# A change to a kernel

A Trainium2 kernel in Tile. Each change is traced through the code before it is run; then its result is given, and at the end why.

## The inputs

From the reference program:

~~~python
D_MODEL = 1024
BATCH = 1
SEQ = 1024
DEPTH = 1
DEC_BATCH = 8
DEC_SEQ = 4
PAST_LEN = 8192
PAGE_SIZE = 128
A_WIDTH = D_MODEL // 2
A_GROUPS = 4
A_GROUP_DIM = A_WIDTH // A_GROUPS
CHUNK = 128
B_HEADS = 8
HEAD_DIM = 64
B_WIDTH = B_HEADS * HEAD_DIM
KV_HEADS = 2
GQA = B_HEADS // KV_HEADS
BLOCK = 64
N_SELECT = 16
WINDOW = 512
CMP_HIDDEN = HEAD_DIM
N_KV_SLOTS = 6
N_PAGED_SLOTS = 4
QBLOCK = 128
D_FF = ((8 * D_MODEL // 3) + 127) // 128 * 128
CONV_W = 3
EPS = 1e-6
NEG = -1e30
FORCE_SCORE = 1e4
PAD_POS = -(2 ** 30)
KV_COLS = N_KV_SLOTS * KV_HEADS * HEAD_DIM
IN_COLS = 2 * A_WIDTH + B_WIDTH + KV_COLS + 3 * B_HEADS + 2 * D_MODEL
SPLIT_IDX = (2 * A_WIDTH, 2 * A_WIDTH + B_WIDTH, 2 * A_WIDTH + B_WIDTH + KV_COLS,
             2 * A_WIDTH + B_WIDTH + KV_COLS + 3 * B_HEADS)
kernel_name = "hybrid_gmlp_nsa_convffn_adaln_step"
~~~

The reference program's inputs, by name, type and shape:

~~~text
x_prompt: float32 [1, 1024, 1024]
x_sample: float32 [8, 4, 1024]
cache_kv: float32 [1, 640, 128, 4, 2, 64]
state_kv_win: float32 [1, 8, 512, 2, 2, 64]
state_ffn_conv: float32 [1, 8, 2, 5632]
page_table: int32 [8, 64]
c_prompt: float32 [1, 1024]
c_sample: float32 [8, 1024]
w_ada: float32 [1, 1024, 6144]
b_ada: float32 [1, 6144]
g_norm1: float32 [1, 1024]
w_in: float32 [1, 1024, 4376]
ln_v_g: float32 [1, 512]
ln_v_b: float32 [1, 512]
w_spatial: float32 [1, 4, 128, 128]
b_spatial: float32 [1, 4, 128]
cmp_pe: float32 [1, 2, 64, 64]
cmp_w1: float32 [1, 2, 64, 64, 64]
cmp_b1: float32 [1, 2, 64]
cmp_w2: float32 [1, 2, 64, 64]
cmp_b2: float32 [1, 2, 64]
w_branch_a: float32 [1, 512, 1024]
w_branch_b: float32 [1, 512, 1024]
w_out: float32 [1, 1024, 1024]
g_norm2: float32 [1, 1024]
w_up: float32 [1, 1024, 5632]
w_conv: float32 [1, 3, 5632]
b_conv: float32 [1, 5632]
w_down: float32 [1, 2816, 1024]
g_final: float32 [1024]
~~~

## The kernel

This version passes the check below. Parts that the changes do not touch are left out, as marked.

~~~python
# ... lines 1 to 4 stand in the diff
F32 = mybir.dt.float32
F32R = mybir.dt.float32r
BF = mybir.dt.bfloat16
I32 = mybir.dt.int32
AF = mybir.ActivationFunctionType
OP = mybir.AluOpType
AX = mybir.AxisListType
PSUM = bass.MemoryType.PSUM
R = 1056
NP = 1024
CH = ((0, 384), (384, 768), (768, 1056))
HR, HB = 528, 264
EPS = 1e-6
NEG = -1e30
AHEAD = 2
# ... lines 20 to 35 left out
            kw["bufs"] = bufs
        return self.pool.tile(shape, dt, **kw)
    def release(self):
        self.pool.release()
# ... lines 40 to 47 stand in the diff
    dram = TP(tc.alloc_tile_pool(name="dram", bufs=1, space=bass.MemoryType.DRAM))
    psum = TP(tc.alloc_tile_pool(name="psum", bufs=1, space=PSUM))
    def pA():
        return psum([128, 512], F32, "A", 3)
    def pT():
        return psum([128, 512], F32, "T", 2)
    def pO():
        return psum([128, 512], F32, "O", 1)
    def pU():
        return psum([128, 512], F32, "U", 2)
    C = new_pool("consts")
    C2 = new_pool("consts2", "right")
    S = new_pool("slots")
    NS = 24
    def slot(dt=F32):
        return S([128, R], dt, "S", NS)
    ident = C([128, 128])
    pool.memset(ident, 1.0)
    pool.affine_select(out=ident, in_=ident, pattern=[[-1, 128]], compare_op=OP.is_equal,
                       fill=0.0, base=0, channel_multiplier=1)
    identb = C2([128, 128], BF)
    dve.tensor_copy(identb, ident)
    ones = C([128, 1])
    pool.memset(ones, 1.0)
    maskb = C2([128, 256], BF)
# ... lines 73 to 77 left out
    rep = C2([128, 128])
# ... lines 79 to 82 left out
    cg4 = C2([128, 4])
# ... lines 84 to 86 left out
    cmp01 = C2([128, 8, 16], BF)
# ... lines 88 to 90 left out
    cmpadd = C2([128, 8, 16], BF)
# ... lines 92 to 112 left out
    grp = C2([128, 128])
# ... lines 114 to 116 left out
    new_win = C2([128, 2, 32], BF)
# ... lines 118 to 122 left out
    new_sel = C2([128, 8, 32], BF)
# ... lines 124 to 128 left out
    old_win = C2([128, 4])
# ... lines 130 to 135 left out
    bt_sel = C2([128, 2, 128])
# ... lines 137 to 149 left out
    W = new_pool("weights", "right")
# ... lines 151 to 179 left out
    WP = 524
    def ada_load(ch, raw, per, queue):
        tiles = []
        for p0 in range(0, 8, per):
            t = raw()
            queue.dma_start(t, A["w_ada"][ch][:, p0 * 512:(p0 + per) * 512])
            tiles.append(t)
        return tiles
    def ada_chunk(ch, tiles, per, own):
        ps = pU()
        for h in range(2):
            for g in range(4):
                k = 4 * h + g
                mm(ps[32 * g:32 * g + 32], sc[:, k], tiles[k // per][:, (k % per) * 512:(k % per + 1) * 512],
                   h == 0, h == 1)
        modev = own()
        copied = act.copy(modev, ps)
        pt = pT()
# ... lines 198 to 200 left out
        dve.tensor_tensor(mod[:, ch * 4:ch * 4 + 4], v[:, :, 0:9],
                          bada[:, ch * 4:ch * 4 + 4, None].to_broadcast([128, 4, 9]), op=OP.add)
# ... lines 203 to 208 left out
    def row_sums(pv, ts):
        w = ts[0].shape[1]
        for i in range(-(-w // 128)):
            n = min(128, w - 128 * i)
            for k, t in enumerate(ts):
                m = mm(pv[0:n, i:i + 1], t[:, 128 * i:128 * i + n], ones, k == 0, k == len(ts) - 1)
        return m
    def rstd_rows(acc, a, b, pv=None):
        w = b - a
        m1 = None
        if pv is None:
            pv = pT()
# ... lines 221 to 230 left out
        pr = pU()
        for i in range(nt):
            n = min(128, w - 128 * i)
            m2 = pe.transpose(pr[:, 128 * i:128 * i + n], y[0:n, i:i + 1].to_broadcast([n, 128]), ident[0:n, 0:n])
# ... lines 235 to 252 left out
    def split(t, hi, lo):
        act.copy(hi, t)
        dve.tensor_tensor(lo, t, hi.bitcast(F32), op=OP.subtract)
    RB = R0([128, R])
    def x_stats(c):
# ... lines 258 to 263 left out
        pv = pT()
        row_sums(pv, sq if c == 1 else sq[0:1])
        act.copy(RB[:, a:b], rstd_rows(None, a, b, pv)[0])
    def x_mult(c):
# ... lines 268 to 278 stand in the diff
        hi = W([128, WP], F32R, "hi", 4)[:, 0:n]
        lo = W([128, WP], F32R, "lo", 4)[:, 0:n]
        split(raw, hi, lo)
        return hi, lo
    def rows_weights(ch):
        return [wload(A["w_rows"][ch][:, p0 * 262:(p0 + 2) * 262], 524) for p0 in range(0, 8, 2)]
    x_load(1)
    x_load(2)
    half = lambda: slot()[:, 0:1024]
    early = {ch: ada_load(ch, half, 2, sync) for ch in (0, 2)}
    wr = rows_weights(2)
    early.update({ch: ada_load(ch, half, 2, sync) for ch in (1, 3)})
    for n, ch in enumerate((0, 2, 1, 3)):
# ... lines 292 to 294 left out
        ada_chunk(ch, early[ch], 2, lambda: slot()[:, 0:512])
    ptab = C2([8, 64], I32)
    act.dma_start(ptab, A["pt"])
    dve.tensor_scalar(ptab, ptab, 0, 639, op0=OP.max, op1=OP.min)
    w1s = [slot() for _ in range(4)]
    for i in range(4):
# ... lines 301 to 308 stand in the diff
    for h in range(2):
        act.dma_start(b2k[64 * h:64 * h + 64], A["b2"][0:64])
    b2v = C2([128, 2, 64])
# ... lines 312 to 315 left out
    hh = [slot(F32R) for _ in range(8)]
    hl = [slot(F32R) for _ in range(8)]
    def h_tile(k, a, b):
# ... lines 319 to 328 left out
        hi = act.copy(hh[k][:, a:b], t)
        return hi, (pool if k % 3 == 2 else dve).tensor_tensor(hl[k][:, a:b], t, hh[k][:, a:b].bitcast(F32),
                                                                 op=OP.subtract)
    def weights_t(src, K):
        hi, lo = [], []
        for p0 in range(0, K, 4):
            n = min(4, K - p0)
            a, b = wload(src[:, p0 * 128:(p0 + n) * 128], n * 128)
            for i in range(n):
                hi.append(a[:, i * 128:(i + 1) * 128])
                lo.append(b[:, i * 128:(i + 1) * 128])
        return hi, lo
    def products(w, xh, xl, a, b, evac, behind=()):
        ps = pA()[:, 0:b - a]
        K = len(xh)
        for k in reversed(range(K)):
            with ExitStack() as queue:
                for step, ins in behind:
                    if K - 1 - k >= step:
                        queue.enter_context(tc.issue_after(ins.ins))
# ... lines 349 to 354 left out
        for a, b in CH:
            products(w, xh, xl, a, b, evac)
    def after(t):
# ... lines 358 to 364 stand in the diff
            for i in range(2):
                hi.append(a[:, i * 262:(i + 1) * 262])
                lo.append(b[:, i * 262:(i + 1) * 262])
        banks = {}
# ... lines 369 to 382 stand in the diff
                    dve.tensor_copy(vn[tt][:, ch * 256:(ch + 1) * 256], ps[:, 0:256])
                else:
                    act.copy(vn[tt][:, ch * 256:(ch + 1) * 256], ps[:, 0:256])
                if ch == 1:
                    act.activation(vn[tt], vn[tt], AF.Gelu_apprx_tanh)
                continue
            rk = R1([128, 256], F32, "rk", 3)[0:n]
            act.copy(rk, ps[:, 0:256])
# ... lines 391 to 397 stand in the diff
                for be in range(2):
                    for dh in range(2):
                        (dve if dh else pool).tensor_copy(
                            xb[64 * dh:64 * dh + 64, :, :, 2 * tt + be, :].rearrange("p d s h -> p s h d"),
                            v[64 * be:64 * be + 64, :, :, dh, :])
    LATE = 9
    KC, VC = slot(), slot()
    kc_of = lambda b: KC[:, b * 128:(b + 1) * 128]
    vc_of = lambda b: VC[:, b * 128:(b + 1) * 128]
    def w1(d, s):
        return w1s[d // 8][:, (d % 8) * 128 + 64 * s:(d % 8) * 128 + 64 * s + 64]
    b1t = C2([128, 1])
    pages, starts, freed = ([], []), [], {}
    def load_pages(items, after=None, share=(1, 4, 6)):
        for n in range(0, len(items), 4):
            i = items[n][2]
            own = len(starts) % 8 in share
            queue, kind = (act, mybir.EngineType.Activation) if own else (sync, mybir.EngineType.SP)
# ... lines 416 to 420 left out
            with ExitStack() as order:
                if len(before) >= 2:
                    order.enter_context(tc.issue_after(before[-2].ins))
                if own and after is not None:
                    order.enter_context(tc.issue_after(after.ins))
                rs = load()
            for (dst, src, _), r in zip(items[n:n + 4], rs):
# ... lines 428 to 434 stand in the diff
        home = "b" if n >= LATE and n % 2 else "a"
        st = (R2B if home == "b" else PG)([128, 32, 256], F32, "st", 1)
        load_pages([(st[:, i], A["pcmp"], b * 64 + half * 32 + i) for i in range(32)], freed.get(home),
                   () if n == 5 else (1, 4, 6))
        paged[n] = st, home
    def compress(n):
        if n not in paged:
            compress_load(n)
        st, home = paged.pop(n)
# ... lines 444 to 467 stand in the diff
    xb = xc[:, :, :, 0:32].rearrange("p d s (n h) -> p d s n h", h=2)
    pool.tensor_copy(xc[:, :, :, 32], pec)
    for c in range(3):
        with behind(last):
            for k in range(8):
                last = h_tile(k, *CH[c])
        rows(2, [(tt, k) for h in (range(4), range(4, 8)) for tt in range(3 * c, 3 * c + 3) for k in h])
    R0.release()
    PG = new_pool("pages")
    with behind(last):
        wr = rows_weights(3)
    rows(3, [(tt, k) for tt in range(5) for k in range(8)])
    compress(0)
    kcb = C2([128, 2, 16])
    dve.memset(kcb, 0.0)
    vcb = C2([128, 4, 128])
    dve.memset(vcb, 0.0)
    ps = pU()
    for d in range(32):
        for s in range(2):
            mm(ps[64 * s:64 * s + 64, 0:33], w1(d, s), xc[:, d, s], d == 0, d == 31)
    dve.tensor_tensor(b1t, ps[:, 32:33], b1, op=OP.add)
    gp = R1([128, 32])
    act.activation(gp.rearrange("p (h n) -> p n h", h=2), ps[:, 0:32].rearrange("p (n h) -> p n h", h=2),
# ... lines 492 to 513 stand in the diff
    vn = [RV([128, 512]) for _ in range(8)] + [RV([32, 512])]
    lng = after(RV2([128, 512], F32, "sg", 2))
    lnb = after(RV2([128, 512], F32, "sg", 2))
    sync.dma_start(lng, bass.AP(tensor=A["ln"].tensor, offset=A["ln"].offset, ap=[[0, 128], [1, 512]]))
# ... lines 518 to 529 left out
        sync.dma_start(wsp4[4 * b:4 * b + 4], A["wspT"][0:4, :, 0:4])
    wsps = RV2([32, 4, 8, 4])
    for g in range(4):
        dve.tensor_tensor(wsps[:, g], wsp4[:, g, None, :].to_broadcast([32, 8, 4]),
                          tri32[0:32].rearrange("p (b t) -> p b t", t=4), op=OP.mult)
# ... lines 535 to 546 stand in the diff
        n = 128 if tt < 8 else 32
        st = RV2([128, 6], F32, "bn", 2)[0:n]
        dve.bn_stats(st, vn[tt])
        dve.bn_aggr(mv[0:n, tt], st)
    vv = C2([128, 9])
    dve.tensor_scalar(vv, mv[:, :, 1], EPS, None, op0=OP.add)
    y = newton_rsqrt(vv, 9)
    for tt in range(9):
        n = 128 if tt < 8 else 32
        dve.tensor_scalar(vn[tt], vn[tt], mv[0:n, tt, 0:1], y[0:n, tt:tt + 1],
                          op0=OP.subtract, op1=OP.mult)
        dve.tensor_tensor(vn[tt], vn[tt], lng[0:n], op=OP.mult)
        dve.tensor_tensor(vn[tt], vn[tt], lnb[0:n], op=OP.add)
# ... lines 560 to 564 left out
    sig_d = dram([16, 128, R])
    stored = []
    def merge_gate(j, sg):
        dense(A["w_t"][10 + j], 8, hh, hl,
              lambda a, b, ps, sg=sg: act.activation(sg[:, a:b], ps, AF.Tanh, scale=0.5))
        dve.tensor_scalar(sg, sg, 0.5, 0.5, op0=OP.mult, op1=OP.add)
        stored.append(pool.dma_start(sig_d[j], sg))
        return sg
    ya_d = dram([4, 128, R])
    for j in range(4):
        u = slot()
        dense(A["w_t"][j], 8, hh, hl,
              lambda a, b, ps, u=u: act.activation(u[:, a:b], ps, AF.Gelu_apprx_tanh))
        for s in range(3):
            w = 512 if s < 2 else 32
            ps = pT()
# ... lines 581 to 588 left out
                mm(ps[:, 0:32], vn[8][:, 128 * j:128 * j + 128], wsps[:, j].rearrange("p b t -> p (b t)"), True, True)
                dve.tensor_tensor(tmp[:, 0:32].rearrange("p (b t) -> p b t", t=4),
                                  ps[:, 0:32].rearrange("p (b t) -> p b t", t=4),
                                  bsp[:, j, None, 0:4].to_broadcast([128, 8, 4]), op=OP.add)
            uc = u[:, 512 * s:512 * s + w]
# ... lines 594 to 600 stand in the diff
    QB = C2([128, 8, 2, 4, 4])
    dve.memset(QB, 0.0)
    k_new = C2([128, 2, 32])
    def query(j):
        q = slot()
        dense(A["w_t"][4 + j], 8, hh, hl,
              lambda a, b, ps, t=q: act.mul(t[:, a:b], ps, 0.125))
        for h in range(2):
            dve.tensor_copy(QB[64 * h:64 * h + 64, :, h, :, j],
                            q[64 * h:64 * h + 64, NP:R].rearrange("p (b t) -> p b t", t=4))
        pool.dma_start(q_d[j], q)
    def key(j):
        kr = slot()
        dense(A["w_t"][8 + j], 8, hh, hl, lambda a, b, ps, t=kr: act.copy(t[:, a:b], ps))
        dve.tensor_copy(k_new[:, j], kr[:, NP:R])
# ... lines 616 to 619 left out
    GR = C2([128, 2, 3])
    GS = C2([128, 8])
    MB = C2([128, 8, 32])
    YCW = C2([128, 2, 128])
    def small(w, tag, bufs):
        return C2([128, w], F32, tag, bufs)
    def block_softmax(gr, bank):
        pt = bank()
# ... lines 628 to 634 left out
        ps = bank()
# ... lines 636 to 649 left out
        pt = bank()
        mm(pt[:, 0:4], rep, g4, True, True)
        dve.tensor_copy(GS[:, 4 * gr:4 * gr + 4], pt[:, 0:4])
        pt = bank()
# ... lines 654 to 667 left out
    def block_values(gr, bank, p, MA):
        pt = bank()
        pe.transpose(pt[:, 0:128], p, ident)
        pct = small(128, "pa", 3)
        act.copy(pct, pt[:, 0:128])
        pt = bank()
        for i in range(4):
            for c in range(4):
                mm(pt[32 * c:32 * c + 32, 32 * i:32 * i + 32], ident[:, 32 * i:32 * i + 32],
                   MA[:, 32 * c:32 * c + 32], True, True)
        dve.tensor_copy(MB[:, 4 * gr:4 * gr + 4], pt[:, 0:128].rearrange("p (b n) -> p b n", n=32))
        po = bank()
        for i in range(4):
            mm(po[32 * i:32 * i + 32, 0:128], pct[:, 32 * i:32 * i + 32], vc_of(4 * gr + i), True, True)
        oc = small(128, "pa", 3)
        dve.tensor_scalar(oc, po[:, 0:128], GR[:, gr, 0:1], None, op0=OP.mult)
        return oc
    def block_turn(gr, bank, oc):
        pt = bank()
        mm(pt[:, 0:128], oc, ident, True, True)
        dve.tensor_copy(YCW[:, gr], pt[:, 0:128])
    blocks = {}
    def block_part(gr, n, bank):
        if n == 0:
            blocks[gr] = block_softmax(gr, bank)
        elif n == 1:
            p, g4 = blocks[gr]
            blocks[gr] = p, block_choice(gr, bank, p, g4)
        elif n == 2:
            blocks[gr] = block_values(gr, bank, *blocks[gr])
        else:
            block_turn(gr, bank, blocks.pop(gr))
    fill = [lambda j=j: query(j) for j in range(4)] + [lambda j=j: key(j) for j in range(2)]
    fill += [lambda j=j: merge_gate(j, slot()) for j in range(16)]
    fill = iter(fill)
    R2B = new_pool("r2b")
    for n in range(9, 14):
        for k in range(4):
            next(fill)()
# ... lines 707 to 713 stand in the diff
        f()
    for b in range(8):
        pool.dma_start(A["o_wsv"][b][508:512], vs_new[4 * b:4 * b + 4, 128:256])
    W.release()
    KX = new_pool("kx", "right")
    R3 = new_pool("r3", "right")
    KH, KL = [], []
    def key_tiles(j, anchor):
        k0, k1 = slot(F32R), slot(F32R)
        l0, l1 = slot(F32R), KX([128, NP], F32R) if j else slot(F32R)
        kr = slot()
        if anchor is not None:
            dve.tensor_copy(kr[0:1, 0:1], anchor[0:1, R - 1:R])
        sync.dma_start(kr[:, 0:NP], A["o_k"][j][:, 0:NP])
        f = kr[:, 0:NP]
        for h, k, l in ((0, k0, l0), (1, k1, l1)):
            own, other = slice(64 * h, 64 * h + 64), slice(64 - 64 * h, 128 - 64 * h)
            act.copy(k[own, 0:NP], f[own])
# ... lines 732 to 734 left out
        KH.append((k0, k1))
        KL.append((l0, l1))
    def queries(i, l):
        c0 = 128 * i
        qs = slot(F32R)
        dve.tensor_copy(qs[0:1, 0:1], l[0:1, 0:1].bitcast(F32))
        for j in range(4):
            q = qt[j][:, c0:c0 + 128]
            for h in range(2):
                own, other = slice(64 * h, 64 * h + 64), slice(64 - 64 * h, 128 - 64 * h)
                c = (4 * h + j) * 128
                act.copy(qs[own, c:c + 128], q[own])
                dve.tensor_tensor(qs[other, c:c + 128], q[own], qs[own, c:c + 128].bitcast(F32), op=OP.subtract)
        return qs
    qt = [slot() for _ in range(4)]
# ... lines 750 to 753 left out
    VV = [slot(), slot()]
    for i in range(2):
        sync.dma_start(VV[i][:, 0:1024].rearrange("p (k c) -> p k c", c=256),
                       A["o_rows"][1][512 * i:512 * i + 512].rearrange("(k p) c -> p k c", p=128))
# ... lines 758 to 764 stand in the diff
    uses = []
    def page_buffer():
        n = len(uses)
        uses.append(None)
        assert n < 4 or uses[n - 4] is not None
        return n, R3S([128, 4, 4, 256], F32, f"st{n % 4}", 1), uses[n - 4] if n >= 4 else None
    YS = R3([128, 8, 32])
    near = {}
    def near_scores(gr):
        use, st, _ = page_buffer()
        st = st.rearrange("p a b c -> p (a b c)")
        wk = st[:, 0:2048].rearrange("p (b n) -> p b n", b=4)
        wv = st[:, 2048:4096].rearrange("p (b k c) -> p b k c", b=4, c=128)
# ... lines 778 to 780 left out
        ps = pU()
# ... lines 782 to 784 left out
        pt = pU()
        for i in range(4):
            mm(pt[32 * i:32 * i + 32, 0:32], QB[:, 4 * gr + i].rearrange("p h t g -> p (h t g)"), k_new[:, 1], True, True)
        s = R3([128, 544], F32, "su", 2)
# ... lines 789 to 791 left out
        nm = R3([128, 1], F32, "sm1", 8)
        dve.tensor_reduce(nm, s, axis=AX.X, op=OP.max, negate=True)
        su = R3([128, 1], F32, "sm1", 8)
# ... lines 795 to 797 left out
        near[gr] = use, wv, s
    def near_turn(gr):
        use, wv, s = near[gr]
        pst = R3([128, 640], F32, "pst", 2)
        pt = pU()
        for k in range(4):
            pe.transpose(pt[:, 128 * k:128 * k + 128], s[:, 128 * k:128 * k + 128], ident)
# ... lines 805 to 810 stand in the diff
        use, wv, pst = near.pop(gr)
        po = pU()
        for k in range(4):
# ... lines 814 to 820 stand in the diff
        mm(pt[:, 0:128], ow, ident, True, True)
        dve.tensor_tensor(YCW[:, gr], YCW[:, gr], pt[:, 0:128], op=OP.add)
    sel_state = {}
    def sel_scores(n):
        b, u = n // 4, n % 4
        if u == 0:
            sel_state[b] = (R3([128, 4], F32, "nm4", 2), R3([128, 4], F32, "s4", 2), [])
        nm4, s4, outs = sel_state[b]
        qb = QB[:, b].rearrange("p h t g -> p (h t g)")
        use, st, after = page_buffer()
        load_pages([(st[:, c, k], A["psel"], b * 64 + 16 * c + 4 * u + k) for c in range(4) for k in range(4)],
                   after, (3, 7))
        s = R3([128, 544], F32, "su", 2)
        w = 512
        if u == 0:
            w = 544
            pt = pU()
            for c in range(4):
                mm(pt[32 * c:32 * c + 32, 0:32], qb, k_new[:, 0], True, True)
            dve.tensor_tensor(s[:, 512:544], pt[:, 0:32], new_sel[:, b], op=OP.add)
        ps = pU()
        for c in reversed(range(4)):
            mm(ps[32 * c:32 * c + 32], qb, st[:, c, :, 0:128], True, True)
        dve.tensor_tensor(s[:, 0:512].rearrange("p (n i) -> p n i", i=64), ps.rearrange("p (n i) -> p n i", i=64),
                          MB[:, b, 8 * u:8 * u + 8, None].to_broadcast([128, 8, 64]), op=OP.add)
        dve.tensor_reduce(nm4[:, u:u + 1], s[:, 0:w], axis=AX.X, op=OP.max, negate=True)
        act.activation(s[:, 0:w], s[:, 0:w], AF.Exp, bias=nm4[:, u:u + 1], accum_out=s4[:, u:u + 1])
        return use, st, s
    def sel_turn(n, s):
        pst = R3([128, 640], F32, "pst", 2)
        pt = pU()
        for k in range(4):
            pe.transpose(pt[:, 128 * k:128 * k + 128], s[:, 128 * k:128 * k + 128], ident)
        dve.tensor_copy(pst[:, 0:512], pt)
# ... lines 855 to 861 stand in the diff
        po = pU()
        for k in range(4):
            for c in range(4):
# ... lines 865 to 871 stand in the diff
    def sel_merge(b):
        nm4, s4, outs = sel_state[b]
        nl = R3([128, 1], F32, "sm1", 8)
        dve.tensor_reduce(nl, nm4, axis=AX.X, op=OP.min)
        n4 = R3([128, 4], F32, "sm4", 4)
        dve.tensor_scalar(n4, cg4, nl, None, op0=OP.mult)
        pt = pU()
        mm(pt[:, 0:4], rep, n4, True, True)
        nM = R3([128, 1], F32, "sm1", 8)
        dve.tensor_reduce(nM, pt[:, 0:4], axis=AX.X, op=OP.min)
        f = R3([128, 4], F32, "sm4", 4)
        act.activation(f, nm4, AF.Exp, scale=-1.0, bias=nM)
        sf = R3([128, 4], F32, "sm4", 4)
        dve.tensor_tensor(sf, s4, f, op=OP.mult)
        su = R3([128, 1], F32, "sm1", 8)
        dve.tensor_reduce(su, sf, axis=AX.X, op=OP.add)
        pt = pU()
        mm(pt[:, 0:1], rep, su, True, True)
        r = R3([128, 1], F32, "sm1", 8)
        dve.reciprocal(r, pt[:, 0:1])
        dve.tensor_scalar(f, f, r, GS[:, b:b + 1], op0=OP.mult, op1=OP.mult)
        o = outs[0]
        dve.tensor_scalar(o, o, f[:, 0:1], None, op0=OP.mult)
        for i in range(1, 4):
            dve.scalar_tensor_tensor(o, outs[i], f[:, i:i + 1], o, op0=OP.mult, op1=OP.add)
        pt = pU()
        mm(pt[:, 0:32], o, rep[:, 0:32], True, True)
        dve.tensor_copy(YS[:, b], pt[:, 0:32])
    ada_next = iter(range(4, 12))
    def ada_late():
        ch = next(ada_next)
        use, st, _ = page_buffer()
        st = st.rearrange("p a b c -> p (a b c)")
        for p0 in (0, 2048):
            sync.dma_start(st[:, p0:p0 + 2048], A["w_ada"][ch][:, p0:p0 + 2048])
        uses[use] = ada_chunk(ch, [st], 8, lambda: R3([128, 544], F32, "su", 2)[:, 0:512])
    def v_of(kt, branch, h):
        c0 = (kt % 4) * 256 + branch * 128 + 64 * h
        return VV[kt // 4][:, c0:c0 + 64]
    def qtile(i):
        qs = q_first if i == TILES[0] else queries(i, KL[1][0])
        c0 = 128 * i
        ps = pT()
        for j in range(4):
            mm(ps[:, 32 * j:32 * j + 32], qt[j][:, c0:c0 + 128], kcb.rearrange("p h n -> p (h n)"), True, True)
        s = R3([128, 8, 16], F32, "cs", 2)
        dve.tensor_tensor(s, ps[:, 0:128].rearrange("p (a n) -> p a n", n=16),
                          cmpadd[:, i, None, :].to_broadcast([128, 8, 16]), op=OP.add)
        m = R3([128, 8], F32, "cm", 4)
# ... lines 921 to 924 left out
        z = R3([128, 8], F32, "cm", 4)
# ... lines 926 to 931 left out
        pt = pT()
        pe.transpose(pt[:, 0:128], s.rearrange("p a n -> p (a n)"), ident)
        ct = R3([128, 128], F32, "ct", 2)
        act.copy(ct, pt[:, 0:128])
        return qs, ct
    def scores(qs, h, j, branch, segs, masks):
        hd = 4 * h + j
        ps = pA()
        kh, kl = KH[branch][h], KL[branch][h]
# ... lines 941 to 955 left out
    def attend(i, j, qs):
# ... lines 957 to 971 left out
        m8 = R3([128, 2, 2, 2], F32, "m8a", 4)
        s8 = R3([128, 2, 2, 2], F32, "s8a", 4)
        tiles, chunks = {}, []
        for branch, parts, kts in ((0, sel, [(k, 128 * k) for k in range(i + 1)]), (1, win, wt)):
            for h in range(2):
                if h == 0 or np_ == 2:
                    S1 = slot()
                P = S1[:, 512 * h:512 * h + 512] if np_ == 1 else S1
                w = 0
                for c, (sg, mk) in enumerate(parts):
                    bk = scores(qs, h, j, branch, sg, mk)
                    n = bk.shape[1]
                    nm = m8[:, branch, h, c:c + 1]
                    dve.tensor_reduce(nm, bk, axis=AX.X, op=OP.max, negate=True)
                    act.activation(P[:, w:w + n], bk, AF.Exp, bias=nm, accum_out=s8[:, branch, h, c:c + 1])
                    chunks.append((P[:, w:w + n], branch, h, c))
                    for kt, k0 in kts:
                        if w <= k0 < w + n:
                            tiles.setdefault((branch, c, kt), []).append((P, k0, v_of(kt, branch, h)))
                    w += n
        gate = G[:, i, 8:24].rearrange("p (b h g) -> p b h g", b=2, h=2)[:, :, :, j]
        r = R3([128, 2, 2], F32, "r4", 4)
        f = R3([128, 2, 2, 2], F32, "f4", 4)
# ... lines 995 to 1004 left out
            dve.reciprocal(r, s8[:, :, :, 0])
            dve.tensor_tensor(f[:, :, :, 0], r, gate, op=OP.mult)
        for e, (P, branch, h, c) in zip(SCALE[np_], chunks):
# ... lines 1008 to 1031 stand in the diff
        if n < len(units):
            i, j = units[n]
            if j == 0:
                tile_of[i] = qtile(i)
            state[n] = attend(i, j, tile_of[i][0])
# ... lines 1037 to 1055 stand in the diff
    ya, ah, al = [], [], []
    def ya_load():
        for i in (0, 2):
            use, st, _ = page_buffer()
            st = st.rearrange("p a b c -> p (a b c)")[:, 0:2 * R].rearrange("p (j r) -> p j r", r=R)
            sync.dma_start(st, ya_d[i:i + 2].rearrange("j p r -> p j r"))
            ya.extend([st[:, 0], st[:, 1]])
            uses[use] = ()
        use, st, _ = page_buffer()
        st = st.rearrange("p a b c -> p (a b c)").rearrange("p (m c) -> p m c", c=512)
        sync.dma_start(st, A["w_ba"].rearrange("m p c -> p m c"))
        return st
    def ya_split(j):
        a, l = slot(F32R), slot(F32R)
        split(ya[j], a, l)
        ah.append(a)
        al.append(l)
    for n in range(len(units) + AHEAD + 1):
        attend_n(n)
        if n in (0, 3):
            near_scores(n // 3)
        elif n in (1, 4):
# ... lines 1078 to 1097 stand in the diff
            wba = ya_load()
    for gr in range(2):
        for j in range(4):
            for h in range(2):
# ... lines 1102 to 1108 left out
    for m in range(8):
# ... lines 1110 to 1113 left out
        dve.tensor_copy(t[0:1, 0:1], al[3].bitcast(F32)[0:1, R - 1:R])
# ... lines 1115 to 1118 left out
        ma.append(t)
    R3S.release()
    R3.release()
    KX.release()
    C2.release()
    W = new_pool("weights3", "right")
# ... lines 1125 to 1128 left out
    def weights(src, K, late=lambda t: t):
        w = [], []
        for k in range(0, K, 4):
            hi, lo = parts(raw_load(src[:, 128 * k:128 * min(k + 4, K)], late))
            w[0].extend(hi)
            w[1].extend(lo)
        return w
    def parts(x):
        n = x.shape[1]
        hi, lo = (W([128, 512], F32R, tag, 4)[:, 0:n] for tag in ("hi", "lo"))
        split(x, hi, lo)
        return [[t[:, c:c + 128] for c in range(0, n, 128)] for t in (hi, lo)]
    N2 = new_pool("n2")
    R4 = new_pool("r4")
    for j in range(4):
        a, l = slot(F32R), slot(F32R)
        split(qt[j], a, l)
        yh.append(a)
        yl.append(l)
    mh = [R4([128, R], F32R) for _ in range(8)]
    ml = [R4([128, R], F32R) for _ in range(8)]
    late = []
    for m in range(8):
        t = slot()
        dve.tensor_copy(t[0:1, 0:1], yl[3].bitcast(F32)[0:1, R - 1:R])
        sync.dma_start(t, sig_d[8 + m])
        def evac(a, b, ps, t=t, m=m):
            ins = dve.tensor_tensor(t[:, a:b], t[:, a:b], ps, op=OP.mult)
            pool.tensor_tensor(t[:, a:b], ma[m][:, a:b], t[:, a:b], op=OP.add)
            late.append(lambda: split(t[:, a:b], mh[m][:, a:b], ml[m][:, a:b]))
            if len(late) > 1:
                with tc.issue_after(ins.ins):
                    late.pop(0)()
        dense(A["w_bb"][m], 4, yh, yl, evac, weights)
    late.pop()()
    gate1, gate2 = mod[:, 16:24], mod[:, 40:48]
    def residual(x, f, gate, a, b, ps, base):
        e = min(b, NP)
        dve.scalar_tensor_tensor(x[:, a:e], ps[:, 0:e - a], gate[:, f, 0:1], base[:, a:e], op0=OP.mult, op1=OP.add)
        if b > NP:
            t = C([128, 8, 4], F32, "rt", 2)
            dve.tensor_tensor(t, ps[:, NP - a:R - a].rearrange("p (b t) -> p b t", t=4),
                              gate[:, f, 1:9, None].to_broadcast([128, 8, 4]), op=OP.mult)
            dve.tensor_tensor(x[:, NP:R].rearrange("p (b t) -> p b t", t=4),
                              base[:, NP:R].rearrange("p (b t) -> p b t", t=4), t, op=OP.add)
# ... lines 1174 to 1184 left out
    x1 = [slot() for _ in range(8)]
    x1_d = dram([8, 128, R])
# ... lines 1187 to 1217 left out
    RU = 1074
# ... lines 1219 to 1223 left out
    def half_products(w, x, banks, behind=()):
        steps = list(behind)
        for c in range(2):
            with ExitStack() as queue:
# ... lines 1228 to 1230 left out
                for k in range(4):
                    hi, lo = (x[k][:, HR * i + HB * c:HR * i + HB * c + HB] for i in range(2))
# ... lines 1233 to 1259 left out
    def first_products(j, behind=()):
# ... lines 1261 to 1267 left out
    def pair_weights(j):
# ... lines 1269 to 1272 left out
        t0, t1 = (R5B([128, RU], F32, "acc", 2) if j == 0 else slot() for _ in range(2))
# ... lines 1274 to 1282 left out
    def pair(j, cst, raws, sums, add_up, begun=None):
# ... lines 1284 to 1304 left out
        def add(up, half, banks, other=None):
# ... lines 1306 to 1311 left out
        w2 = parts(s2)
# ... lines 1313 to 1340 left out
    def turned(x, t):
# ... lines 1342 to 1387 left out
    def ff_pair(c):
        (a, b), k0 = CH[c], len(ff[c])
        w = b - a
        for k in (k0, k0 + 1):
            home = (0 if k < 6 else 1, 2 if k < 6 else 0 if k < 16 else 1, 0 if k < 6 else 1 if k < 16 else 2)[c]
            t = R6([128, 768], F32R, "ff", 16) if home == 1 else R6B([128, 768], F32R, "ff", 6) if home else slot(F32R)
            hi, lo = t[:, 0:w], t[:, 384:384 + w]
# ... lines 1395 to 1399 left out
    def down(m, f, ps, k0, k1, behind=()):
# ... lines 1401 to 1426 left out
    for n, (a, b) in enumerate(CH):
# ... lines 1428 to 1432 left out
        banks = {}
# ... lines 1434 to 1479 left out
def layouts(np, i):
# ... lines 1481 to 1491 left out
    def stat(a):
        K, M = a.shape
# ... lines 1494 to 1496 left out
    data = [v[:, 0:256], v[:, 256:512], kv[:, 0:256], np.concatenate([kv[:, 384:512], kv[:, 640:768]], 1)]
# ... lines 1498 to 1529 left out
def kernel(**inputs):
# ... lines 1531 to 1544 left out
    rows, kt = r["o_rows"], r["o_k"]
# ... lines 1546 to 1555 left out
~~~

## The check

Each version is built for the chip and then run in the instruction-level simulator with its race detector on. The run must end, and the outputs must be finite and agree with the reference within bounds. A version can fail by a data race, a semaphore race, a deadlock, NaN or inf, wrong values, a read of memory that it has not written, or a refusal by the build. The simulator fills memory that was never written with NaN and refuses most reads of bytes that still belong to an earlier tile. Tile gives a tile its slot at its first write; tiles of one tag take their slots in the order in which the code first writes them, while other ready work may be reordered; a deadlock over slots is found when the kernel is built.

## Change 1, to the kernel above

~~~diff
--- before.py
+++ after.py
@@ -1,4 +1,4 @@
-from contextlib import ExitStack
+from contextlib import ExitStack, contextmanager
 import concourse.bass as bass
 import concourse.tile as tile
 from concourse import mybir
@@ -40,8 +40,22 @@
 def step_kernel(tc, A):
     nc = tc.nc
     sync, act, dve, pool, pe = nc.sync, nc.scalar, nc.vector, nc.gpsimd, nc.tensor
+    early_pe = []
     def mm(out, lhsT, rhs, start, stop):
-        return pe.matmul(out, lhsT, rhs, start=start, stop=stop)
+        if not early_pe:
+            return pe.matmul(out, lhsT, rhs, start=start, stop=stop)
+        with tc.high_priority(), behind(early_pe[-1]):
+            return pe.matmul(out, lhsT, rhs, start=start, stop=stop)
+    @contextmanager
+    def front(ins=()):
+        early_pe.append(ins)
+        yield
+        early_pe.pop()
+    def behind(ins):
+        queue = ExitStack()
+        for i in ins:
+            queue.enter_context(tc.issue_after(i.ins))
+        return queue
     def new_pool(name, side=None):
         kw = {} if side is None else {"side": side}
         return TP(tc.alloc_tile_pool(name=name, bufs=1, reuse_waits="tile", **kw))
@@ -268,11 +282,6 @@
         a, b = CH[c]
         for k in range(8):
             (pool if k % 3 == 2 else dve).tensor_tensor(xs[k][:, a:b], xs[k][:, a:b], RB[:, a:b], op=OP.mult)
-    def behind(ins):
-        queue = ExitStack()
-        for i in ins:
-            queue.enter_context(tc.issue_after(i.ins))
-        return queue
     def wload(src, n):
         raw = W([128, WP], F32, "raw", RAWS)[:, 0:n]
         wq.dma_start(raw, src)
@@ -301,8 +310,10 @@
         sync.dma_start(w1s[i][:, 0:1024], A["w1"][:, i * 8:(i + 1) * 8].rearrange("p d c -> p (d c)"))
     pec = R1([128, 32, 2])
     act.dma_start(pec, A["pe"])
-    w2 = C2([128, 64])
-    act.dma_start(w2, A["w2"])
+    w2 = C2([128, 2, 64])
+    dve.memset(w2, 0.0)
+    for s in range(2):
+        act.dma_start(w2[64 * s:64 * s + 64, s], A["w2"][64 * s:64 * s + 64])
     b1 = C2([128, 1])
     act.dma_start(b1, A["b1"])
     b2k = C2([128, 1])
@@ -358,7 +369,8 @@
         dve.tensor_copy(t[0:1, 0:1], G[0:1, 6, 12:13])
         return t
     G = C2([128, 9, 24])
-    vs_new = C2([32, 256])
+    vs_new = C2([128, 256])
+    dve.memset(vs_new, 0.0)
     def rows(ch, steps=[(tt, k) for tt in range(9) for k in range(8)]):
         hi, lo = [], []
         for a, b in wr:
@@ -369,14 +381,16 @@
         for tt, k in steps:
             n = 128 if tt < 8 else 32
             c0 = tt * 128
+            x0 = min(c0, R - 128)
             if k == 0:
-                banks[tt] = pA()[0:n, 0:262]
+                banks[tt] = pA()[:, 0:262]
             ps = banks[tt]
-            mm(ps, hh[k][:, c0:c0 + n], hi[k], k == 0, False)
-            mm(ps, hh[k][:, c0:c0 + n], lo[k], False, False)
-            mm(ps, hl[k][:, c0:c0 + n], hi[k], False, k == 7)
+            mm(ps, hh[k][:, x0:x0 + 128], hi[k], k == 0, False)
+            mm(ps, hh[k][:, x0:x0 + 128], lo[k], False, False)
+            mm(ps, hl[k][:, x0:x0 + 128], hi[k], False, k == 7)
             if k < 7:
                 continue
+            ps = ps[c0 - x0:128]
             dve.tensor_copy(G[0:n, tt, 6 * ch:6 * ch + 6], ps[:, 256:262])
             if ch < 2:
                 if ch == 0 and tt in VD:
@@ -391,7 +405,7 @@
             pool.dma_start(A["o_rows"][ch - 2][c0:c0 + n], rk)
             if ch == 3:
                 if tt == 8:
-                    dve.tensor_copy(vs_new, rk)
+                    dve.tensor_copy(vs_new[0:32], rk)
                 continue
             if tt < 8:
                 v = rk.rearrange("p (s h e d) -> p s h e d", s=2, h=2, e=2)
@@ -428,7 +442,7 @@
                 d = queue.dma_start(dst, src[bass.ds(r, 1)].rearrange("g p c -> p (g c)"))
             before.append(d)
             starts.append(d)
-    hidden = {}
+    hidden = []
     paged = {}
     def compress_load(n):
         b, half = n // 2, n % 2
@@ -444,24 +458,26 @@
         ps = pU()
         for d in range(32):
             for s in range(2):
-                mm(ps[64 * s:64 * s + 64, 0:128], w1(d, s),
-                   st[:, :, s * 128 + 4 * d:s * 128 + 4 * d + 4], d == 0, d == 31)
-        hidden[n] = ps, home
-    def compress_end(n):
-        b, half = n // 2, n % 2
-        ps, home = hidden.pop(n)
+                m = mm(ps[64 * s:64 * s + 64, 0:128], w1(d, s),
+                       st[:, :, s * 128 + 4 * d:s * 128 + 4 * d + 4], d == 0, d == 31)
+            if d == 0 and hidden:
+                compress_end(m)
         g = PG([128, 2, 64], F32, "g", 1)
         freed[home] = act.activation(g.rearrange("p h n -> p n h"), ps[:, 0:128].rearrange("p (n h) -> p n h", h=2),
                                      AF.Gelu_apprx_tanh, bias=b1t)
+        hidden.append((n, g))
+    def compress_end(m=None):
+        n, g = hidden.pop()
+        b, half = n // 2, n % 2
+        q0 = 64 * half
         pt = pU()
-        for h in range(2):
-            mm(pt[64 * h:64 * h + 64, 0:64], w2[0:64], g[0:64, h], True, True)
+        with behind([m] if m else []):
+            for h in range(2):
+                mm(pt[64 * h:64 * h + 64, 0:64], w2[:, 0], g[:, h], True, True)
+            for h in range(2):
+                mm(pt[q0:q0 + 64, 64 + 64 * h:128 + 64 * h], g[:, h], w2[:, 1], True, True)
         dve.tensor_scalar(kc_of(b)[:, 64 * half:64 * half + 64], pt[:, 0:64], b2k, None, op0=OP.add)
-        pt = pU()
-        q0 = 64 * half
-        for h in range(2):
-            mm(pt[q0:q0 + 64, 64 * h:64 * h + 64], g[64:128, h], w2[64:128], True, True)
-        dve.tensor_tensor(vc_of(b)[q0:q0 + 64], pt[q0:q0 + 64, 0:128],
+        dve.tensor_tensor(vc_of(b)[q0:q0 + 64], pt[q0:q0 + 64, 64:192],
                           b2v[q0:q0 + 64].rearrange("p h d -> p (h d)"), op=OP.add)
     last = []
     xc = R1([128, 32, 2, 33])
@@ -492,22 +508,20 @@
                    AF.Gelu_apprx_tanh, bias=b1t)
     pt = pT()
     for h in range(2):
-        mm(pt[64 * h:64 * h + 64, 0:16], w2[0:64], gp[0:64, 16 * h:16 * h + 16], True, True)
+        mm(pt[64 * h:64 * h + 64, 0:16], w2[0:64, 0], gp[0:64, 16 * h:16 * h + 16], True, True)
     for h in range(2):
         dve.tensor_scalar(kcb[64 * h:64 * h + 64, h], pt[64 * h:64 * h + 64, 0:16],
                           b2k[64 * h:64 * h + 64], None, op0=OP.add)
     pt = pT()
-    mm(pt[0:32, 0:64], gp[64:128], w2[64:128], True, True)
+    mm(pt[0:32, 0:64], gp[64:128], w2[64:128, 1], True, True)
     vt = R1([32, 64])
     dve.tensor_tensor(vt, pt[0:32, 0:64], b2v[0:32, 0], op=OP.add)
     for j in range(4):
         dve.tensor_tensor(vcb[32 * j:32 * j + 32, j].rearrange("p (h d) -> p h d", h=2),
                           vt[:, None, :].to_broadcast([32, 2, 64]), hblk, op=OP.mult)
-    compress_end(0)
     rows(3, [(tt, k) for tt in range(5, 9) for k in range(8)])
     wr = rows_weights(0)
     compress(1)
-    compress_end(1)
     R1.release()
     RV = new_pool("rv", "right")
     RV2 = new_pool("rv2", "right")
@@ -535,12 +549,10 @@
     for ch in range(2):
         rows(ch, [(tt, k) for tt in range(5) for k in range(8)])
         compress(2 + 2 * ch)
-        compress_end(2 + 2 * ch)
         rows(ch, [(tt, k) for tt in range(5, 9) for k in range(8)])
         if ch == 0:
             wr = rows_weights(1)
             compress(3)
-            compress_end(3)
     mv = RV2([128, 9, 2])
     dve.memset(mv, 1.0)
     for tt in range(9):
@@ -594,7 +606,6 @@
             pool.tensor_tensor(uc, uc, tmp[:, 0:w], op=OP.mult)
         sync.dma_start(ya_d[j], u)
         compress(5 + j)
-        compress_end(5 + j)
     RV2.release()
     RV.release()
     q_d = dram([4, 128, R])
@@ -707,7 +718,6 @@
             if n > 10 and k % 2 == 0 and n < 13:
                 block_part(0, 2 * (n - 11) + k // 2, pT)
         compress(n)
-        compress_end(n)
     for n in (14, 15):
         compress_load(n)
     for f in fill:
@@ -758,7 +768,7 @@
     q_first = queries(TILES[0], KL[0][0])
     for n in (14, 15):
         compress(n)
-        compress_end(n)
+    compress_end()
     R2B.release()
     PG.release()
     R3S = new_pool("r3s")
@@ -805,6 +815,7 @@
         act.copy(pst[:, 0:512], pt)
         pt = pU()
         pe.transpose(pt[0:32, 0:128], s[:, 512:544], ident)
+        pool.memset(pst[:, 512:640], 0.0)
         dve.tensor_copy(pst[0:32, 512:640], pt[0:32, 0:128])
         near[gr] = use, wv, pst
     def near_values(gr):
@@ -814,7 +825,7 @@
             for i in range(4):
                 mm(po[32 * i:32 * i + 32, 0:128], pst[:, 128 * k + 32 * i:128 * k + 32 * i + 32], wv[:, i, k], k == 0, False)
         for i in range(4):
-            mm(po[32 * i:32 * i + 32, 0:128], pst[0:32, 512 + 32 * i:544 + 32 * i], vs_new[:, 128:256], False, True)
+            mm(po[32 * i:32 * i + 32, 0:128], pst[:, 512 + 32 * i:544 + 32 * i], vs_new[:, 128:256], False, True)
         ow = R3([128, 128], F32, "ou", 5)
         uses[use] = act.copy(ow, po[:, 0:128])
         pt = pU()
@@ -855,7 +866,8 @@
         if n % 4 == 0:
             pt = pU()
             pe.transpose(pt[0:32, 0:128], s[:, 512:544], ident)
-            dve.tensor_copy(pst[0:32, 512:640], pt[0:32, 0:128])
+            pool.memset(pst[:, 512:544], 0.0)
+            dve.tensor_copy(pst[0:32, 512:544], pt[0:32, 0:32])
         return pst
     def sel_values(n, use, st, pst):
         b, u = n // 4, n % 4
@@ -865,7 +877,7 @@
                 mm(po[32 * c:32 * c + 32, 0:128], pst[:, 128 * k + 32 * c:128 * k + 32 * c + 32],
                    st[:, c, k, 128:256], k == 0, k == 3 and not (u == 0 and c == 0))
         if u == 0:
-            mm(po[0:32, 0:128], pst[0:32, 512:544], vs_new[:, 0:128], False, True)
+            mm(po[0:32, 0:128], pst[:, 512:544], vs_new[:, 0:128], False, True)
         o = R3([128, 128], F32, "ou", 5)
         uses[use] = act.copy(o, po[:, 0:128])
         sel_state[b][2].append(o)
@@ -1008,24 +1020,38 @@
             fc = f[:, branch, h, c:c + 1]
             (dve if e == "d" else pool).tensor_scalar(P, P, fc, None, op0=OP.mult)
         return tiles
-    def combine(i, j, tiles, ct):
+    def turn(tiles):
+        by = {}
+        for (branch, c, kt), hs in tiles.items():
+            for h, (P, k0, v) in enumerate(hs):
+                by.setdefault((branch, h), {})[k0] = P, v
+        order = []
+        for branch in range(2):
+            n = len(by[branch, 0])
+            cuts = [(k, min(4, n - k)) for k in range(0, n, 4)]
+            for k, w in cuts:
+                sides = [(0, 1)] if w < 3 else [(0,), (1,)]
+                for hs in sides:
+                    pt = pT()
+                    for a, h in enumerate(hs):
+                        for b in range(w):
+                            P = by[branch, h][128 * (k + b)][0]
+                            c = 128 * (a * w + b)
+                            pe.transpose(pt[:, c:c + 128], P[:, 128 * (k + b):128 * (k + b) + 128], ident)
+                    for a, h in enumerate(hs):
+                        P = by[branch, h][128 * k][0]
+                        act.copy(P[:, 128 * k:128 * (k + w)], pt[:, 128 * a * w:128 * (a + 1) * w])
+                order.extend((branch, 128 * (k + b)) for b in range(w))
+        return [[(h, *by[branch, h][k0], k0) for h in (1, 0)] for branch, k0 in reversed(order)]
+    def values(i, j, blocks, ct):
         po = pO()[:, 0:128]
         mm(po, vcb[:, j], ct, True, False)
-        todo = sorted(tiles.items(), key=lambda x: x[0][:2])
-        for t0 in range(0, len(todo), 2):
-            two = todo[t0:t0 + 2]
-            pt = pT()
-            for a, (_, hs) in enumerate(two):
-                for h, (P, c, v) in enumerate(hs):
-                    pe.transpose(pt[:, 256 * a + 128 * h:256 * a + 128 * h + 128], P[:, c:c + 128], ident)
-            n = 256 * len(two)
-            pp = R3([128, 512], F32, "pp", 2)
-            act.copy(pp[:, 0:n], pt[:, 0:n])
-            for a, (_, hs) in enumerate(two):
-                for h, (P, c, v) in enumerate(hs):
-                    mm(po[64 * h:64 * h + 64], v, pp[:, 256 * a + 128 * h:256 * a + 128 * h + 128],
-                       False, t0 + a == len(todo) - 1)
+        with front():
+            for n, hs in enumerate(blocks):
+                for h, P, v, k0 in hs:
+                    m = mm(po[64 * h:64 * h + 64], v, P[:, k0:k0 + 128], False, n == len(blocks) - 1)
         dve.tensor_copy(qt[j][:, 128 * i:128 * i + 128], po)
+        return m
     units = [(i, j) for i in TILES for j in range(4)]
     tile_of, state = {}, {}
     def attend_n(n):
@@ -1037,19 +1063,20 @@
     def combine_n(n):
         if 0 <= n < len(units):
             i, j = units[n]
-            combine(i, j, state.pop(n), tile_of[i][1])
+            return [values(i, j, turn(state.pop(n)), tile_of[i][1])]
+        return []
     held, turned = {}, {}
-    def sel_first(m):
-        if 0 < m <= 32:
-            turned[m - 1] = sel_turn(m - 1, held[m - 1][2])
-        if 0 <= m < 32:
-            held[m] = sel_scores(m)
-    def sel_second(m):
-        if 0 < m <= 32:
-            use, st, _ = held.pop(m - 1)
-            sel_values(m - 1, use, st, turned.pop(m - 1))
-            if m % 4 == 0:
-                sel_merge(m // 4 - 1)
+    def sel_step(m, ins):
+        with front(ins):
+            if m < 32:
+                held[m] = sel_scores(m)
+            if m:
+                use, st, _ = held.pop(m - 1)
+                sel_values(m - 1, use, st, turned.pop(m - 1))
+        if m and m % 4 == 0:
+            sel_merge(m // 4 - 1)
+        if m < 32:
+            turned[m] = sel_turn(m, held[m][2])
     work = [i + 1 + min(i + 1, 5) + 6 for i, _ in units]
     due = [33 * sum(work[0:n + 1]) // sum(work) for n in range(len(units))] + [33] * (AHEAD + 1)
     m = 0
@@ -1078,20 +1105,17 @@
             near_turn(n // 3)
         mine = range(m, due[n])
         m = max(m, due[n])
-        for k in mine[0:1]:
-            sel_first(k)
         if n >= len(units):
             for j in range(4)[2 * (n - len(units)):2 * (n - len(units)) + 2]:
                 ya_split(j)
-        combine_n(n - AHEAD)
+        ins = combine_n(n - AHEAD)
         if n in (1, 5):
             near_values(n // 5)
         if 1 <= n <= 4:
             block_part(1, n - 1, pU)
         for k in mine:
-            if k > mine[0]:
-                sel_first(k)
-            sel_second(k)
+            sel_step(k, ins)
+            ins = []
         if n % 4 == 1 and n < 32:
             ada_late()
         if n == len(units) - 1:
~~~

### Trace

1. The diff, hunk by hunk.
- `mm` gains `tc.high_priority()` and `behind(early_pe[-1])` inside `front`; `behind` moves up.
- `w2` becomes [128, 2, 64], zeroed, with two DMAs into the diagonal blocks.
- `vs_new` becomes [128, 256], zeroed, with rows 0:32 written.
- `rows`: the stationary is always 128 columns from `x0`; `ps = ps[c0 - x0:128]` before evacuation (tag "A").
- `compress` takes over the Gelu into `g` (tag "g", 1 slot); `compress_end` runs inside the next `compress` and uses one "U" tile.
- The prompt compression reads `w2[0:64, 0]` and `w2[64:128, 1]`.
- The explicit `compress_end(n)` calls go; one `compress_end()` stays at the end.
- `near_turn`, `sel_turn`: `pool.memset` on `pst`; the closing matmuls take 128 rows.
- `combine` splits into `turn` (copies back into `P`) and `values`; tag "pp" goes.
- `sel_first`/`sel_second` become `sel_step`.

2. `rows` at the last tile. For tt = 0..7, x0 = c0 and `ps[0:128]` is the old view. For tt = 8: c0 = 1024, x0 = 928, columns 928:1056, so `ps[96:128]` holds tokens 1024..1055. The readers write `G[0:32]`, `vn[8]` and `rk[0:32]` from partition 96. Is the partition shift legal? Each has one input, in PSUM, 32 partitions from a quadrant start. The Trainium skill ("VectorE: DVE Perf Modes") states the hang and the compiler refusal for two SBUF inputs with different starts, and its model covers inputs and outputs in different quadrants. For ScalarE, a shift in `act.copy(rk, ps[:, 0:256])` is new; `act.copy(qs[own...], q[own])` does not shift. The Trainium skill does not say whether it is allowed, so this stays open. Columns 928:1024 of `hh` are written by `h_tile` for c = 2 (768:1056) before tt = 6..8.

3. `w2`. `g[:, h]` holds 128 partitions from the Gelu. `w2[:, 0]` is zero on 64:128, so the K product equals the old one over `g[0:64]`; `w2[:, 1]` is zero on 0:64, giving the V product. Both operands are float32, with K = 128. K lands in columns 0:64, V in 64:192 on partitions q0:q0+64, read as `pt[q0:q0 + 64, 64:192]`. Every matmul has start and stop set; a start clears bits and leaves data, so nothing is lost. All four use full rows, so no two row tiles share the bank.

4. Slots in `compress`. Trip n: `ps = pU()` is written at d = 0, then `compress_end` takes the second "U" slot for `pt`, reads `g(n-1)` and releases `pt` after two DVE reads. Then `g(n)` needs the single "g" slot, freed by those four matmuls, which sit behind `m` only. `m` needs the pages `st(n)`, whose slot waits on the matmuls that read the earlier `st` of the same pool and whose loads on ACT, if any, are queued behind `freed[home]`, the Gelu of n-1, which needs neither `pt` nor `g(n)`. Is `hidden` left non-empty? Each `compress` pops one and pushes one; the final call pops n = 15 before `PG.release()`.

5. Who reads `KC`/`VC` after the deferral? Group 0 needs b = 0..3, n up to 7, ended inside `compress(8)`; `block_part(0, ...)` starts at n = 11. Group 1 runs in the attention loop, after `compress_end()`. Does deferral across pool releases matter? `compress_end(1)` now runs after `R1.release()`, but reads `g` (PG), `w2`, `b2k`, `b2v` (C2). `b2v` is written before `compress(0)`. The pending `g` holds no PSUM slot across other work.

6. Padding. `vs_new` rows 32:128 are zero from the memset; the DMA of `vs_new[4 * b:4 * b + 4]` is unchanged. `pst[:, 512:640]` is memset and rows 0:32 overwritten, in program order of the same tile, which Tile orders. `sel_values` reads only `pst[:, 512:544]` when u == 0, and `sel_turn` writes it when n % 4 == 0: the same trips. Zero times zero adds nothing on rows 32:128.

7. `turn`. Keys are inserted per (branch, c, kt) with h = 0 then 1, so `enumerate(hs)` gives h. k0 runs 0, 128, ... for the selected branch. For the window, `wt` is in lines left out; `by[branch, h][128 * (k + b)]` needs contiguous multiples of 128. With n = 8: cuts (0,4), (4,4), one head per bank, columns 0:512. With n = 5: (0,4), (4,1), the last with both heads, columns 0:256. With w = 2: a·w + b runs 0..3, 512 columns. The copy writes exactly the columns its own transposes read, after them through `pt`. With `np_ == 1` the heads own disjoint halves of `S1`. In `values`, `(h, P, v, k0)` matches the unpacking, and `P[:, k0:k0 + 128]` is the transposed block as `pp` was.

8. Accumulation in `po`. `mm(po, vcb[:, j], ct, True, False)` is outside `front`, and the accumulating matmuls have high priority. Can one pass the start? They write the same bytes of one tile, so the write-after-write edge puts the start first, and the Trainium skill ("PSUM — Partial Sum Buffer") states that matmuls complete in program order. Stop is set on the last block for both heads.

9. `sel_step`. m = 0: scores 0, turn 0. m = 1: scores 1, values 0, turn 1. m = 4: scores 4 creates `sel_state[1]`, values 3, merge 0. m = 32: values 31, merge 7. `due` ends at 33. "su" (2 slots): s(m) is now read in its own step, so less is held. "pst" (2 slots): turned[m] is held to the next step; `near_turn(0)` and `near_values(0)` share n = 1, while group 1 spans n = 4 to 5. With work for i = 0 at 8 of a total 512 and i = 7 at 19, at most two steps fall in a trip, and `TILES` is left out. If steps fall in n = 4: near holds one slot, turned[m-1] is read before turned[m] is allocated, so two suffice. The assertion `uses[n - 4] is not None`: at scores(m), open uses are m-1, and a near buffer; the old code also ran scores(m) before values(m-1), the same count. "ou" (5): four outputs plus `ow`; values 4 follows merge 0.

10. Ordering edges. `behind(ins)` points only to the last matmul of `values`, earlier in program order, so no backward edge forms. That matmul needs "T", "O" and `P`, none held by the step behind it. `tc.high_priority` is a builder name on which the Trainium skill does not say anything; reordering among "U" tiles keeps first-write order.

11. Space. C2 grows by 256 B for `w2`; `vs_new` keeps 1024 B per partition; R3 loses 4096 B of "pp".

12. Weighing. No certain fault appears. Open items are the ScalarE read from PSUM partition 96 (H), `wt` unseen, and a slot deadlock under raised priority (D). The riskiest new access is the in-place `act.copy(P[:, 128 * k:128 * (k + w)], pt[...])`, closed by its read of `pt`, which follows the transposes of those same columns. The forecast is a pass.

Verdict before the run: it passes the check (chance of passing: 66 in 100).

### Result

The version read memory that it had not written, or went out of bounds.

~~~text
RuntimeError: Attempt to read data for sbuf tensor t174_611 (id: 165) accessed memory that's uninitialized
~~~

## Trying a fix

The message reports a read of SBUF tensor `t174_611` (id 165) where it was never written; it names neither line nor instruction. The printed order yields one such read. `b1t` is first written by `dve.tensor_tensor(b1t, ps[:, 32:33], b1, op=OP.add)` in the prompt compression, but `compress(0)` is called above it. Formerly that call issued only the page products, and the Gelu with `bias=b1t` ran in the later `compress_end(0)`. The change moved the Gelu into `compress`, so trip 0 reads `b1t` before its first write, and no dependency can order it behind a later one. A repair must trace the Gelu of trip 0 after that write. Placing the call where `compress_end(0)` stood achieves this and keeps the deferred `compress_end`. All later trips already follow the write; no other printed reader precedes its writer.

~~~diff
--- before.py
+++ after.py
@@ -494,5 +494,4 @@
         wr = rows_weights(3)
     rows(3, [(tt, k) for tt in range(5) for k in range(8)])
-    compress(0)
     kcb = C2([128, 2, 16])
     dve.memset(kcb, 0.0)
@@ -520,4 +519,5 @@
         dve.tensor_tensor(vcb[32 * j:32 * j + 32, j].rearrange("p (h d) -> p h d", h=2),
                           vt[:, None, :].to_broadcast([32, 2, 64]), hblk, op=OP.mult)
+    compress(0)
     rows(3, [(tt, k) for tt in range(5, 9) for k in range(8)])
     wr = rows_weights(0)
~~~

The Gelu of trip 0 now follows the write of `b1t`, and `hidden` still gets trip 0 before `compress(1)` ends it. The prompt's "U" tile has its last reader traced before the call, and trip 0 asks for one "U" tile, so two slots suffice; no space is added. The page loads are traced slightly later but keep their order. What remains is a fault hidden behind this one: the raised priorities, the PSUM reads from partition 96, or the in-place copies in `turn`. Chance of passing: 77 in 100.

The patched version passed the check.

The pass confirms that tracing trip 0 below the write of `b1t` removes the uninitialized read and that no hidden fault stops the check; the patched version was not run on a chip. This is a cure. It gives up tracing the page products of trip 0 ahead of the prompt compression. By the printed order, directly below the `dve.tensor_tensor(b1t, ...)` line should also serve as a place; that was not run.

## Why change 1 failed

The deciding rule is that Tile's dependencies follow the order in which the lines are written, so a read written first does not wait for a later write. In the passing kernel the activation sat in `compress_end`, and `compress_end(0)` was called after the `b1t` line; that call order protected it.

A chip would be harmed too (not run): the Gelu for n = 0 would add whatever bytes lay in that SBUF slot as its bias, and `kc_of(0)` and `vc_of(0)` for half 0 would be built from the wrong `g`.

The trace in hindsight. Step 1 recorded the move, "`compress` takes over the Gelu into `g`", but no step listed that instruction's operands. Step 4 followed the slots of `ps`, `pt` and `g` for a general trip n and never ran n = 0. Step 5 checked the operands left in `compress_end`, "reads `g` (PG), `w2`, `b2k`, `b2v` (C2)", which were delayed and so safe, and skipped the Gelu's `bias=b1t`, the read that moved above its writer. Step 12's "No certain fault appears" was therefore false; this fault holds on every schedule.

Some smaller slips had no part in the failure. Step 2 put the PSUM input "32 partitions from a quadrant start", but partition 96 is itself the start of a quadrant. Step 4 wrote that each `compress` pops one entry of `hidden`, but `compress(0)` finds it empty and pops none. Step 9 gave the total of `work` as 512, but over tiles 0 to 7 it is 4 × 114 = 456; the bound of two steps a trip still holds. Step 4 named the Gelu of n-1 as `freed[home]`, but n = 9 is the first use of home "b" and has none, and from n = 10 on it is the Gelu of n-2.

The open items of step 12, the ScalarE read at `ps[c0 - x0:128]`, the unseen `wt` and the raised priority, remain in the patched version and did not stop the check; that says nothing about the chip.

To carry over. When an instruction moves from one helper into another that is called earlier, list every operand it reads, bias and scale included, and check at the first call site that the line writing each one stands above that call.
